# A change to a kernel

A Trainium2 kernel in raw Bass. Each change is traced through the code before it is run; then its result is given, and at the end why.

## The inputs

From the reference program:

~~~python
D_MODEL = 1024
BATCH = 1
SEQ = 256
DEPTH = 2
CTX_LEN = 256
GRID_W = 64
HEAD_DIM = 64
D_MIX = D_MODEL
SSD_WIDTH = 3 * D_MIX // 8
SSD_HEADS = SSD_WIDTH // HEAD_DIM
SSD_GROUPS = 2
SSD_STATE = 64
SSD_CHUNK = 128
HYENA_WIDTH = D_MIX // 4
HYENA_ORDER = 2
HYENA_BANDS = 16
HYENA_POS_DIM = 1 + 2 * HYENA_BANDS
HYENA_FILTER_HIDDEN = 64
MLSTM_WIDTH = D_MIX - SSD_WIDTH - HYENA_WIDTH
MLSTM_HEADS = MLSTM_WIDTH // HEAD_DIM
MLSTM_CHUNK = 128
SHORT_CONV = 3
N_GROUPS = 4
EXPERTS_PER_GROUP = 8
N_EXPERTS = N_GROUPS * EXPERTS_PER_GROUP
TOP_K_IN_GROUP = 2
EXPERT_HIDDEN = 256
N_MOD = 6
EPS = 1e-6
SSD_CONV_CH = SSD_WIDTH + 2 * SSD_GROUPS * SSD_STATE
IN_SIZES = (SSD_WIDTH, SSD_CONV_CH, 2 * SSD_HEADS, (HYENA_ORDER + 1) * HYENA_WIDTH,
            2 * MLSTM_WIDTH, MLSTM_WIDTH, MLSTM_WIDTH, 4 * MLSTM_HEADS)
IN_COLS = sum(IN_SIZES)
kernel_name = 'hybrid_ssd_hyena_mlstm_hmoe_dit'
~~~

The reference program's inputs, by name, type and shape:

~~~text
x: float32 [1, 256, 1024]
c: float32 [1, 1024]
ctx: float32 [1, 256, 1024]
c_ctx: float32 [1024]
w_mod: float32 [2, 1024, 6144]
b_mod: float32 [2, 6144]
norm1_w: float32 [2, 1024]
norm2_w: float32 [2, 1024]
w_in: float32 [2, 1024, 3364]
w_out: float32 [2, 1024, 1024]
ssd_conv_w: float32 [2, 3, 640]
ssd_conv_b: float32 [2, 640]
ssd_dt_bias: float32 [2, 2, 6]
ssd_a_log: float32 [2, 2, 6]
ssd_d: float32 [2, 6]
ssd_norm_w: float32 [2, 384]
hy_conv_w: float32 [2, 3, 768]
hy_conv_b: float32 [2, 768]
hy_pos_w1: float32 [2, 33, 64]
hy_pos_b1: float32 [2, 64]
hy_pos_w2: float32 [2, 64, 64]
hy_pos_b2: float32 [2, 64]
hy_pos_w3: float32 [2, 64, 1024]
hy_freq: float32 [2, 64]
hy_decay: float32 [2, 2, 2, 256]
hy_skip: float32 [2, 2, 256]
ml_conv_w: float32 [2, 3, 768]
ml_conv_b: float32 [2, 768]
ml_gate_b: float32 [2, 2, 2, 6]
ml_norm_w: float32 [2, 384]
grp_router_w: float32 [2, 1024, 4]
grp_router_b: float32 [2, 4]
exp_router_w: float32 [2, 1024, 32]
exp_router_b: float32 [2, 32]
moe_w_gate: float32 [2, 4, 8, 1024, 256]
moe_w_up: float32 [2, 4, 8, 1024, 256]
moe_w_down: float32 [2, 4, 8, 256, 1024]
final_norm_w: float32 [1024]
~~~

## The kernel

This version passes the check below. Parts that the changes do not touch are left out, as marked.

~~~python
from contextlib import ExitStack
import concourse.bass as bass
from concourse import mybir
import numpy as np
F32 = mybir.dt.float32
U32 = mybir.dt.uint32
I32 = mybir.dt.int32
BF16 = mybir.dt.bfloat16
ALU = mybir.AluOpType
ACT = mybir.ActivationFunctionType
AX = mybir.AxisListType
P = 128
D = 1024
KB = D // P
L = 256
DEPTH = 2
NT = 4
# ... lines 18 to 21 left out
MIXW = HEADS * HD
HYW = 256
# ... lines 24 to 36 left out
NEG = -1.0e30
MAGIC = 12582912.0
BANKS = 8
SLOTS = 4
# ... lines 41 to 50 left out
MORE_PRODUCTS, MORE_DVE = 4, 6
# ... lines 52 to 61 stand in the diff
    def tick(self, sem, *names, by=1):
        self.count[sem] = self.count.get(sem, 0) + by
        for n in names:
            self.at[n] = (sem, self.count[sem])
        return by
    def due(self, name):
        assert self.first or name in self.at, name
        sem, value = self.at.get(name, ("dve_done", 1000))
        return self.sems[sem], value
def build(nc, A, out, at, first):
    tally = Tally(at, first)
    tick, due = tally.tick, tally.due
    with ExitStack() as ctx:
        def sb(name, cols, dt=F32):
            return ctx.enter_context(nc.sbuf_tensor(name, [P, cols], dt))
        def sem(name):
            tally.sems[name] = ctx.enter_context(nc.semaphore(name))
# ... lines 79 to 84 stand in the diff
        route_in = [sem(f"route{l}_in") for l in range(DEPTH)]
        rows_in = [sem(f"rows{b}_in") for b in range(4)]
        rows_out = [sem(f"rows{b}_out") for b in range(2)]
        pairs_in = [sem(f"pairs{t}_in") for t in range(NT)]
        pool_done = sem("pool_done")
        more_pe = [sem(f"more_pe{l}") for l in range(DEPTH)]
        more_act = [sem(f"more_act{l}") for l in range(DEPTH)]
        more_dve = [sem(f"more_dve{l}") for l in range(DEPTH)]
        more_rows_in = [sem(f"more_rows{l}_in") for l in range(DEPTH)]
        more_rows_out = [sem(f"more_rows{l}_out") for l in range(DEPTH)]
        more_weights = [sem(f"more_weights{l}_in") for l in range(DEPTH)]
# ... lines 96 to 98 left out
        ident = sb("ident", P)
        ident16 = sb("ident16", P, BF16)
        ones = sb("ones", P)
        mask16 = sb("mask16", 2 * P, BF16)
        keep = sb("keep", 4 * P)
        dftc = sb("dftc", 2 * L)
# ... lines 105 to 110 left out
        iom = sb("iom", EXPERTS)
# ... lines 112 to 117 stand in the diff
        wg_raw = sb("wg_raw", KB * 36)
# ... lines 119 to 126 left out
        modc = sb("modc", DEPTH * 6 * KB * 2)
        ab = sb("ab", 4 * KB * 2)
        grow = sb("grow", 2 * D)
        small = sb("small", 64)
        xbc = sb("xbc", 5 * 512)
        qkT = sb("qkT", 6 * 512)
# ... lines 133 to 136 left out
        big = sb("big", 9 * 512)
# ... lines 138 to 140 left out
        ysum = sb("ysum", NT * MIXW)
# ... lines 142 to 147 left out
            print("sbuf left", nc.sbuf_bytes_remaining)
# ... lines 149 to 156 stand in the diff
        dftn_v = dftn[:, :].rearrange("p (q t f) -> p q t f", q=2, t=2)
# ... lines 158 to 163 stand in the diff
        wg_v = wg[:, :].rearrange("p (k y r) -> p k y r", k=KB, y=2)
        rw_v = rw[:, :].rearrange("p (k n) -> p k n", k=KB)
        x_v = x[:, :].rearrange("p (t d) -> p t d", t=NT)
        hT_v = hT[:, :].rearrange("p (k n) -> p k n", k=KB)
        yT_v = hT_v
        modc_v = modc[:, :].rearrange("p (l m k s) -> p l m k s", l=DEPTH, m=6, s=2)
        ab_v = ab[:, :].rearrange("p (n k s) -> p n k s", n=4, s=2)
# ... lines 171 to 201 left out
        decays = hfilt[:, 1024:1024 + 4 * HYW]
# ... lines 203 to 228 left out
        def _(sp):
            def weight(name, src, k):
# ... lines 231 to 236 left out
                with nc.allow_non_contiguous_dma(reason="rows of a kilobyte"):
                    sp.dma_start(slot_v(s, k)[:, :, 0:src.shape[-1]], src).then_inc(
                        slot_in[s], tick(f"slot{s}_in", ("load", name), by=16))
# ... lines 240 to 245 stand in the diff
                    sp.wait_ge(*due(("gcolp zero",)))
# ... lines 247 to 254 stand in the diff
                                ("hy_skip", 4)):
                    src = A[name][l]
                    src = src.rearrange("w (b c) -> (w b) c", c=P) if len(src.shape) == 2 else \
                        src.rearrange("(b c) -> b c", c=P)
                    fetch(g, prow[r:r + n, :], src)
                    r += n
                for d in range(2):
                    fetch(g, gcolp[32 * d:32 * d + HEADS, 0:1], A["ssd_dt_bias"][l, d].unsqueeze(1))
                    fetch(g, gcolp[64 + 32 * d:64 + 32 * d + HEADS, 0:1], A["ml_gate_b"][l, d, 1].unsqueeze(1))
                    fetch(g, gcolp[64 + 32 * d:64 + 32 * d + HEADS, 1:2], A["ml_gate_b"][l, d, 0].unsqueeze(1))
                    fetch(g, gcolp[32 * d:32 * d + HEADS, 2:3], A["ssd_a_log"][l, d].unsqueeze(1))
                win = A["w_in"][l].rearrange("(p k) n -> p k n", k=KB)
                fetch(g, wgr_v[:, :, 0:12], win[:, :, COL_DT:COL_DT + 12])
                fetch(g, wgr_v[:, :, 12:36], win[:, :, COL_G:COL_G + 24])
                fetch(g, rw_v[:, :, 0:4], A["grp_router_w"][l].rearrange("(p k) n -> p k n", k=KB))
                fetch(g, rw_v[:, :, 4:36], A["exp_router_w"][l].rearrange("(p k) n -> p k n", k=KB))
                fetch(g, rb[:, 0:4], A["grp_router_b"][l].partition_broadcast(P))
                fetch(g, rb[:, 4:36], A["exp_router_b"][l].partition_broadcast(P))
                fetch(g, ssdd[:, :], A["ssd_d"][l].partition_broadcast(P))
                fetch(g, w1[0:POS, :], A["hy_pos_w1"][l])
                fetch(g, w2[0:FH, :], A["hy_pos_w2"][l])
                fetch(g, w3[0:FH, :], A["hy_pos_w3"][l])
                for c, name in enumerate(("hy_pos_b1", "hy_pos_b2", "hy_freq")):
                    fetch(g, hcol[0:FH, c:c + 1], A[name][l].unsqueeze(1))
                fetch(g, decays,
                      A["hy_decay"][l].rearrange("e o c -> (e o c)").partition_broadcast(P))
            def modulation(l, n):
                wm = A["w_mod"][l].rearrange("(p k) n -> p k n", k=KB)
                weight(("mod", l, n), wm[:, :, 256 * n:256 * n + 256], KB)
            for l in range(DEPTH):
                t0 = 0 if l == 0 else 2
                if l == 0:
                    fetch("cond_in", cond_v[:, :, 0], A["c"][0].rearrange("(p k) -> p k", k=KB))
                    fetch("cond_in", cond_v[:, :, 1], A["c_ctx"].rearrange("(p k) -> p k", k=KB))
# ... lines 289 to 314 stand in the diff
                for who in ("pe", "act", "dve"):
# ... lines 316 to 324 stand in the diff
                for j in range(EXPERTS + EXTRA[l]):
# ... lines 326 to 365 left out
        def _(pe):
            def product(name):
                n = len(products)
                products.append(name)
                at[("bank", name)] = n % BANKS
                if n >= BANKS:
                    old = products[n - BANKS]
                    pe.wait_ge(*due(("read", old)))
                    if old[0] == "down":
                        pe.wait_ge(*due(("read left", old)))
                return banks[n % BANKS]
            def made(name, *also):
                return tick("pe_done", ("made", name), *also)
            def mm(o, a, b, s=True, e=True, **k):
                return nc.tensor.matmul(o, a, b, start=s, stop=e, **k)
            def slot(name, k):
                return slot_v(at[("slot", name)], k)
            def stage_end(l, stage):
                pe.drain().then_inc(pe_done, tick("pe_done", ("end", "pe", l, stage)))
# ... lines 385 to 419 stand in the diff
                        pe.wait_ge(*due(("xn", l, 1)))
# ... lines 421 to 426 stand in the diff
                    pe.wait_ge(*due(("wg", l)))
# ... lines 428 to 430 left out
                def filter_step(n):
                    if n == 0:
                        b = product(("hid1", l))
                        mm(b[0:FH, 0:L], w1[0:POS, :], feats[0:POS, :]).then_inc(pe_done, made(("hid1", l)))
                    elif n == 1:
                        b = product(("hid2", l))
                        pe.wait_ge(*due(("sin", l, 0)))
                        mm(b[0:FH, 0:L], w2[0:FH, :], hid_c[0:FH, :]).then_inc(pe_done, made(("hid2", l)))
                    elif n == 2:
                        for t in range(2):
                            for e in range(2):
                                b = product(("taps", l, t, e))
                                pe.wait_ge(*due(("sin", l, 1)))
                                mm(b[:, :], hid_c[0:FH, t * P:(t + 1) * P], w3[0:FH, 512 * e:512 * e + 512]).then_inc(pe_done, made(("taps", l, t, e)))
# ... lines 445 to 499 left out
                for c in range(NT):
# ... lines 501 to 508 left out
                    for blk in range(3):
# ... lines 510 to 516 stand in the diff
                    for q, r in enumerate((EX, ES, ND, RS)):
                        last = nc.tensor.transpose(b[:, q * P:(q + 1) * P], r[:, c * P:(c + 1) * P], ident[:, :])
# ... lines 519 to 521 left out
                mm(b[:, :], ones[:, :], MX).then_inc(pe_done, made(("dcb", l)))
                stage_end(l, "inproj")
                units = [(i, d, i if d == 0 else BACK[i]) for i in range(NT) for d in range(2)]
                def weights_of(u):
# ... lines 526 to 538 left out
                    for g in range(2):
                        b = product(("cb", l, u, g))
                        mm(b[:, 0:P], xbc_v[64 * g:64 * g + 64, 3, ck], xbc_v[64 * g:64 * g + 64, 4, ck]).then_inc(pe_done, made(("cb", l, u, g)))
# ... lines 542 to 547 left out
                def outputs_of(u):
                    i, d, c = units[u]
                    ck = slice(c * P, (c + 1) * P)
                    if c >= t0:
# ... lines 552 to 563 left out
                        if i > 0:
                            b = product(("yi", l, u))
                            pe.wait_ge(*due(("state", l, u - 2)))
                            mm(b[:, 0:384], xbc_v[:, 4, ck], sst_v[:, d, :]).then_inc(pe_done, made(("yi", l, u)))
# ... lines 568 to 585 left out
                for u in range(len(units)):
# ... lines 587 to 596 stand in the diff
                    for blk in range(3):
# ... lines 598 to 608 left out
                for o in range(2):
# ... lines 610 to 617 left out
                    for n, mat in enumerate((dftc_v[:, :, 0:P], dftn_v[:, 1, :, :], dftc_v[:, :, P:L],
                                             dfts_v[:, :, P:L])):
                        b = product(("zf", l, o, n))
                        pe.wait_ge(*due(("zt", l, o)))
# ... lines 622 to 629 stand in the diff
                        for s in streams:
                            for q in range(4):
                                inv = invc_v if q < 2 else invs_v
# ... lines 633 to 638 stand in the diff
                        b = product(("grow", l, 0, s, q))
                        pe.wait_ge(*due(("gdiag", l, 0, s)))
                        mm(b[:, :], ones[:, :], diag_v[s][:, 512 * q:512 * q + 512]).then_inc(pe_done, made(("grow", l, 0, s, q)))
                for q in range(4):
                    pe.wait_ge(*due(("load", ("wout", l, q))))
                for t in range(t0, NT):
                    for half in range(2):
                        b = product(("out", l, t, half))
                        for q in range(2):
                            w = slot(("wout", l, 2 * half + q), KB)
                            for k in range(KB):
                                last = mm(b[:, 256 * q:256 * q + 256], yT_v[:, k, t * P:(t + 1) * P], w[:, k, :],
                                          k == 0, k == KB - 1)
# ... lines 652 to 658 stand in the diff
                        pe.wait_ge(*due(("xn", l, 2)))
# ... lines 660 to 677 left out
                for s in streams:
                    for q in range(2):
                        b = product(("grow", l, 1, s, q))
                        pe.wait_ge(*due(("gdiag", l, 1, s)))
                        mm(b[:, :], ones[:, :], diag_v[s][:, 512 * q:512 * q + 512]).then_inc(pe_done, made(("grow", l, 1, s, q)))
                b = product(("rank", l))
                pe.wait_ge(*due((f"route{l}_in",)))
                pe.wait_ge(*due(("chosen", l)))
                for t in range(t0, NT):
                    for before in range(t0, t):
                        mm(b[:, 32 * t:32 * t + 32], ones[:, :], chosen_v[:, before, :], before == t0, False)
                    mm(b[:, 32 * t:32 * t + 32], tri, chosen_v[:, t, :], t == t0, True)
# ... lines 690 to 704 stand in the diff
# ... lines 705 to 776 left out
        def consumer(who, eng, sem_name):
            done = tally.sems[sem_name]
            def step(ins, *names):
                ins.then_inc(done, tick(sem_name, ("own", who), *names))
                eng.wait_ge(*due(("own", who)))
            def bank(name):
                return banks[at[("bank", name)]]
            def stage_end(l, stage):
                eng.drain().then_inc(done, tick(sem_name, ("end", who, l, stage)))
                for other in ("pe", "act", "dve"):
                    if other != who:
                        eng.wait_ge(*due(("end", other, l, stage)))
            return step, bank, stage_end
        @block.gpsimd
        def _(pool):
# ... lines 792 to 797 left out
            for l in range(DEPTH):
# ... lines 799 to 823 left out
                for u in range(4):
                    pool.wait_ge(rows_in[u], tally.count[f"rows{u}_in"])
# ... lines 826 to 840 left out
        def _(act):
            step, bank, stage_end = consumer("act", act, "act_done")
# ... lines 843 to 867 stand in the diff
                            act.wait_ge(*due(("x updated", l - 1, t)))
                        fn(hsum[:, 0:D], src[:, t, :], ACT.Square, ("ss", l, n, t), accum_out=small[:, t:t + 1])
                    act.wait_ge(*due(("rinv", l, n)))
# ... lines 871 to 876 stand in the diff
                    fn(hT_v[:, k, 0:L], b[:, 0:L], ACT.Identity, ("read", ("h1", l, k, 0)),
                       scale=ab_v[:, 0, k, 1:2], bias=ab_v[:, 1, k, 1:2])
# ... lines 879 to 883 left out
                act.wait_ge(*due(("decay", l)))
# ... lines 885 to 921 left out
                for c in range(NT):
                    act.wait_ge(*due(("made", ("xtok", l, c))))
                    b = bank(("xtok", l, c))
                    fn(xtok_v[:, c, :], b[:, :], ACT.Copy, ("read", ("xtok", l, c)))
# ... lines 926 to 932 stand in the diff
                    fn(cols_v[:, c, :, :], b[:, :], ACT.Copy, ("read", ("cols", l, c)))
# ... lines 934 to 954 left out
# ... lines 955 to 969 stand in the diff
# ... lines 970 to 984 left out
                for o in range(2):
                    for s in streams:
                        act.wait_ge(*due(("made", ("hz", l, o, s))))
                        b = bank(("hz", l, o, s))
# ... lines 989 to 996 stand in the diff
                        act.wait_ge(*due(("made", ("grow", l, 0, s, q))))
                        b = bank(("grow", l, 0, s, q))
                        fn(grow_v[:, s, :].rearrange("p (j k) -> p k j", k=KB)[:, 4 * q:4 * q + 4, :], b[:, :].rearrange(
# ... lines 1000 to 1006 stand in the diff
                        b = bank(("h2", l, k, 0))
                        fn(hT_v[:, k, 0:L], b[:, 0:L], ACT.Identity, ("read", ("h2", l, k, 0)),
# ... lines 1009 to 1015 left out
                for s in streams:
                    for q in range(2):
                        act.wait_ge(*due(("made", ("grow", l, 1, s, q))))
                        b = bank(("grow", l, 1, s, q))
                        fn(grow_v[:, s, :].rearrange("p (j k) -> p k j", k=KB)[:, 4 * q:4 * q + 4, :], b[:, :].rearrange(
                            "p (k j) -> p k j", k=4), ACT.Copy, ("read", ("grow", l, 1, s, q)), ("grow in", l, 1, s))
                act.wait_ge(*due(("r1", l)))
# ... lines 1023 to 1031 stand in the diff
                    if j >= 2:
# ... lines 1033 to 1045 left out
                with act.If(act.value_load(more_flag[0:1, :], min_val=0, max_val=MORE_ITEMS) != 0):
                    with act.Fori(0, MORE_ITEMS - EXTRA[l]) as i:
                        act.wait_ge(more_pe[l], i * MORE_PRODUCTS + 3)
                        nc.scalar.activation(sg_v[0:R, 0, :], banks[2][0:R, 0:EH], ACT.Silu).then_inc(more_act[l], 1)
            t0 = 2
            for t in range(2, NT):
                act.wait_ge(*due(("x updated", DEPTH - 1, t)))
# ... lines 1053 to 1056 left out
        def _(dve):
            step, bank, stage_end = consumer("dve", dve, "dve_done")
# ... lines 1059 to 1062 left out
            def tt(o, a, b, op, *names):
                step(V.tensor_tensor(o, a, b, op), *names)
            def stt(o, a, s, b, op0, op1, *names):
                step(V.scalar_tensor_tensor(o, a, s, b, op0, op1), *names)
            def copy(o, a, *names):
# ... lines 1068 to 1089 stand in the diff
                    two = two_v[t - t0]
                    dve.wait_ge(*due(("pairs", l, t)))
# ... lines 1092 to 1100 stand in the diff
                streams = range(0 if l == 0 else 1, 2)
# ... lines 1102 to 1123 stand in the diff
                    ts(small[:, 4:8], small[:, 0:4], 1.0 / width, EPS, MUL, ADD)
                    step(V.reciprocal(small[:, 4:8], small[:, 4:8]), n)
                def norm(n, first_tile):
                    for t in range(first_tile, NT):
                        dve.wait_ge(*due(("ss", l, n, t)))
                    rms(("rinv", l, n), None, None, D, None)
                    dve.wait_ge(*due(("rstd", l, n)))
# ... lines 1131 to 1136 stand in the diff
                    o = hT_v[:, k, L:2 * L]
                    i_ = b[:, 0:L]
                    if l % 2:
# ... lines 1140 to 1145 stand in the diff
                sp_in, na = t3, U
# ... lines 1147 to 1362 left out
                for u in range(len(units)):
                    prep(u)
# ... lines 1365 to 1372 stand in the diff
                    y, y3 = ys_v[:, t, :], ys_v[:, t, :].rearrange("p (h c) -> p h c", h=HEADS)
# ... lines 1374 to 1398 left out
                for t in range(t0, NT):
# ... lines 1400 to 1408 stand in the diff
                ns = len(streams)
                for o in range(2):
# ... lines 1411 to 1415 left out
                    for fb in range(2):
# ... lines 1417 to 1424 left out
                        tt(yr, yr, a, SUB)
# ... lines 1426 to 1433 stand in the diff
                        z = hy_v[:, c, n0:512]
                        ts(ht1[:, n0:512], b[:, n0:512], small[:, 44 + 2 * o + c:45 + 2 * o + c], None, MUL, None,
# ... lines 1436 to 1439 left out
                        if o == 1 and l % 2:
# ... lines 1441 to 1446 stand in the diff
                        tt(diag_v[s].rearrange("p (k j) -> p k j", k=KB),
                           ident[:, :].unsqueeze(1).broadcast_to([P, KB, P]),
                           modc_v[:, l, 3 * n + 2, :, 1 - s:2 - s].broadcast_to([P, KB, P]), MUL, ("gdiag", l, n, s))
                gate_diagonals(0)
                for t in range(t0, NT):
                    for half in range(2):
# ... lines 1453 to 1455 left out
                        dve.wait_ge(*due(("grow in", l, 0, t // 2)))
                        tt(ysum[:, 0:512], b[:, :], grow_v[:, t // 2, cs_], MUL, ("read", ("out", l, t, half)))
                        tt(x_v[:, t, cs_], x_v[:, t, cs_], ysum[:, 0:512], ADD)
# ... lines 1459 to 1465 stand in the diff
                    ts(hT_v[:, k, L:2 * L], b[:, 0:L], ab_v[:, 2, k, 0:1], ab_v[:, 3, k, 0:1], MUL, ADD,
# ... lines 1467 to 1522 left out
                dve.wait_ge(*due((f"route{l}_in",)))
# ... lines 1524 to 1545 left out
                for q in range(2):
                    dve.wait_ge(*due(("made", ("grow", l, 1, 1, q))))
                for y, share in enumerate((den, m2)):
# ... lines 1549 to 1555 left out
                       ALU.is_equal)
# ... lines 1557 to 1563 stand in the diff
                copy(weight_of[:, 0:ITEMS], b[:, 0:ITEMS])
# ... lines 1565 to 1579 left out
                step(V.tensor_reduce(experts_of, each, AX.X, ADD))
# ... lines 1581 to 1588 stand in the diff
                    if j >= 2:
# ... lines 1590 to 1647 left out
def constants():
# ... lines 1649 to 1651 left out
    mask = np.stack([np.where(s_gt_l, NEG, 0.0), np.where(s_gt_l.T, NEG, 0.0)], 1)
    keep = np.ones((P, 4, P), f4)
# ... lines 1654 to 1699 left out
~~~

## The check

Each version is built for the chip and then run in the instruction-level simulator with its race detector on. The run must end, and the outputs must be finite and agree with the reference within bounds. A version can fail by a data race, a semaphore race, a deadlock, NaN or inf, wrong values, a read of memory that it has not written, or a refusal by the build. The simulator fills memory that was never written with NaN and refuses most reads of bytes that still belong to an earlier tile.

## Change 1, to the kernel above

~~~diff
--- before.py
+++ after.py
@@ -52,10 +52,15 @@
 BACK = (1, 0, 3, 2)
 MOD_SLOTS = 6 * D // 256
 MOD_FIRST = range(2 * D // 256)
-MOD_INPROJ = MOD_FIRST.stop
-MOD_UNITS = [MOD_INPROJ + 1 + u for u in range(2 * NT)]
-MOD_FINAL = range(MOD_UNITS[-1] + 1, MOD_SLOTS - 4)
-MOD_HYENA = [range(MOD_SLOTS - 4, MOD_SLOTS - 2), range(MOD_SLOTS - 2, MOD_SLOTS)]
+def mods_during(l):
+    own = [(l, n) for n in range(MOD_FIRST.stop, MOD_SLOTS)]
+    return own + ([(l + 1, n) for n in MOD_FIRST] if l + 1 < DEPTH else [])
+def mods_of_unit(l, u):
+    return mods_during(l)[2 * u:2 * u + 2]
+def mods_of_hyena(l, o):
+    return mods_during(l)[4 * NT + 4 * o:4 * NT + 4 * o + 4]
+def vectors_after(parts):
+    return [(l, n // 4) for l, n in parts if n % 4 == 3]
 class Tally:
     def __init__(self, at, first):
         self.at, self.first, self.count, self.sems = at, first, {}, {}
@@ -79,6 +84,7 @@
             return tally.sems[name]
         pe_done, act_done, dve_done = sem("pe_done"), sem("act_done"), sem("dve_done")
         cond_in = sem("cond_in")
+        mod_bias_in, nw_in = sem("mod_bias_in"), [sem(f"nw{l}_in") for l in range(DEPTH)]
         consts_in, x_in, norm_in, out_written = sem("consts_in"), sem("x_in"), sem("norm_in"), sem("out_written")
         params_in = [sem(f"params{l}_in") for l in range(DEPTH)]
         slot_in = [sem(f"slot{s}_in") for s in range(MOE_SLOTS)]
@@ -112,6 +118,8 @@
         prow = sb("prow", P)
         pcol = sb("pcol", P)
         cond = sb("cond", 2 * KB)
+        condp = sb("condp", 32 * KB)
+        four = sb("four", 2)
         bmod = sb("bmod", DEPTH * 6 * KB)
         nw = sb("nw", 2 * KB)
         gcolp = sb("gcolp", 4)
@@ -149,8 +157,8 @@
         wg, w3 = xtok[:, :], ktok[:, 0:1024]
         cols, dcb = hT[:, 1536:1536 + NT * 4 * P], hT[:, 3584:3584 + NT * P]
         wx, wv = hT[:, 0:1158], big[:, 0:2 * 4 * 384]
-        def modrow(l, n):
-            return qkT[:, 0:512] if l and n in MOD_FIRST else grow[:, 3 * D // 2:2 * D]
+        def modrow(m):
+            return grow[:, m % 2 * D:m % 2 * D + D]
         mask_v = mask16[:, :].rearrange("p (d s) -> p d s", d=2)
         dftc_v = dftc[:, :].rearrange("p (t f) -> p t f", t=2)
         dfts_v = dfts[:, :].rearrange("p (t f) -> p t f", t=2)
@@ -158,6 +166,7 @@
         invc_v = invc[:, :].rearrange("p (b t) -> p b t", b=2)
         invs_v = invs[:, :].rearrange("p (b t) -> p b t", b=2)
         cond_v = cond[:, :].rearrange("p (k s) -> p k s", s=2)
+        condp_v = condp[:, :].rearrange("p (k s) -> p k s", k=KB)
         bmod_v = bmod[:, :].rearrange("p (l m k) -> p l m k", l=DEPTH, m=6)
         nw_v = nw[:, :].rearrange("p (n k) -> p n k", n=2)
         wgr_v = wg_raw[:, :].rearrange("p (k n) -> p k n", k=KB)
@@ -240,6 +249,9 @@
             def fetch(group, dst, src):
                 with nc.allow_non_contiguous_dma(reason="small parameters"):
                     sp.dma_start(dst, src).then_inc(tally.sems[group], tick(group, (group,), by=16))
+            def norm_weights(l):
+                fetch(f"nw{l}_in", nw_v[:, 0, :], A["norm1_w"][l].rearrange("(p k) -> p k", k=KB))
+                fetch(f"nw{l}_in", nw_v[:, 1, :], A["norm2_w"][l].rearrange("(p k) -> p k", k=KB))
             def parameters(l):
                 g = f"params{l}_in"
                 if l == 0:
@@ -247,8 +259,8 @@
                 else:
                     for who in ("pe", "act", "dve"):
                         sp.wait_ge(*due(("end", who, l - 1, "router")))
-                fetch(g, nw_v[:, 0, :], A["norm1_w"][l].rearrange("(p k) -> p k", k=KB))
-                fetch(g, nw_v[:, 1, :], A["norm2_w"][l].rearrange("(p k) -> p k", k=KB))
+                if l:
+                    norm_weights(l)
                 r = 0
                 for name, n in (("ssd_conv_w", 15), ("ssd_conv_b", 5), ("hy_conv_w", 18), ("hy_conv_b", 6),
                                 ("ml_conv_w", 18), ("ml_conv_b", 6), ("ssd_norm_w", 3), ("ml_norm_w", 3),
@@ -289,26 +301,27 @@
                     fetch("cond_in", ident[:, :], A["const_ident"])
                     for n in MOD_FIRST[:SLOTS]:
                         modulation(0, n)
-                    for name, t in (("mask", big[:, 0:2 * P]), ("keep", keep), ("dftc", dftc),
+                    fetch("x_in", x_v[:, 0:2, :], A["ctx"][0].rearrange("(t p) d -> p t d", p=P))
+                    fetch("x_in", x_v[:, 2:4, :], A["x"][0].rearrange("(t p) d -> p t d", p=P))
+                    for layer in range(DEPTH):
+                        fetch("mod_bias_in", bmod_v[:, layer], A["b_mod"][layer].rearrange("(m p k) -> p m k", m=6, k=KB))
+                    norm_weights(0)
+                    for n in MOD_FIRST[SLOTS:]:
+                        modulation(0, n)
+                    parameters(0)
+                    for name, t in (("mask", ysum[:, 0:2 * P]), ("keep", keep), ("dftc", dftc),
                                     ("dfts", dfts), ("dftn", dftn), ("invc", invc), ("invs", invs),
                                     ("tcol", tcol), ("iom", iom)):
                         fetch("consts_in", t[:, :], A["const_" + name])
                     fetch("consts_in", feats[0:POS, :], A["const_feats"])
-                    for layer in range(DEPTH):
-                        fetch("consts_in", bmod_v[:, layer], A["b_mod"][layer].rearrange("(m p k) -> p m k", m=6, k=KB))
-                    fetch("x_in", x_v[:, 0:2, :], A["ctx"][0].rearrange("(t p) d -> p t d", p=P))
-                    fetch("x_in", x_v[:, 2:4, :], A["x"][0].rearrange("(t p) d -> p t d", p=P))
-                    for n in MOD_FIRST[SLOTS:]:
-                        modulation(0, n)
-                    parameters(0)
                 win = A["w_in"][l].rearrange("(p k) n -> p k n", k=KB)
                 for name, c0, n in (("qk", COL_QK, 768), ("xbc", COL_XBC, 640), ("v", COL_V, 384),
                                     ("z", COL_Z, 384), ("o", COL_O, 384), ("hy", COL_HY, 768)):
                     for q in range((n + 255) // 256):
                         w = min(256, n - 256 * q)
                         weight((name, l, q), win[:, :, c0 + 256 * q:c0 + 256 * q + w], KB)
-                for n in range(MOD_FIRST.stop, MOD_SLOTS):
-                    modulation(l, n)
+                for part in mods_during(l):
+                    modulation(*part)
                 wo = A["w_out"][l].rearrange("(k p) n -> p k n", p=P)
                 for q in range(4):
                     weight(("wout", l, q), wo[:, :, 256 * q:256 * q + 256], KB)
@@ -316,9 +329,6 @@
                     sp.wait_ge(*due(("end", who, l, "hyena")))
                 for name, dst in (("tri", tri), ("iota", iota), ("items", items), ("pair_no", pair_no)):
                     fetch(f"route{l}_in", dst, A["const_" + name])
-                if l + 1 < DEPTH:
-                    for n in MOD_FIRST:
-                        modulation(l + 1, n)
                 wgt = A["moe_w_gate"][l].rearrange("g e (p k) f -> (g e) p k f", k=KB)
                 wup = A["moe_w_up"][l].rearrange("g e (p k) f -> (g e) p k f", k=KB)
                 wdn = A["moe_w_down"][l].rearrange("g e (f p) d -> (g e) p f d", p=P)
@@ -385,35 +395,32 @@
                 pe.wait_ge(*due(("end", "act", l, stage)))
                 pe.wait_ge(*due(("end", "dve", l, stage)))
             def modulation(l, n):
-                m, q = n // 4, n % 4
                 b = product(("mod", l, n))
                 pe.wait_ge(*due(("load", ("mod", l, n))))
                 w = slot(("mod", l, n), KB)
                 for k in range(KB):
-                    last = mm(b[0:2, 0:256], cond_v[:, k, :], w[:, k, :], k == 0, k == KB - 1)
+                    g = k % 4
+                    last = mm(b[32 * g:32 * g + 32, 0:256], condp_v[:, k, :], w[:, k, :], k < 4, k >= 4)
                 last.then_inc(pe_done, made(("mod", l, n), ("used", ("mod", l, n))))
-                if q % 2:
-                    b = product(("modc", l, m, q // 2))
-                    pe.wait_ge(*due(("modrow", l, n)))
-                    for k in range(KB):
-                        last = nc.tensor.transpose(b[0:64, 2 * k:2 * k + 2], modrow(l, n)[0:2, k::KB], ident[0:2, 0:2])
-                    last.then_inc(pe_done, made(("modc", l, m, q // 2)))
-            def next_mods(part):
-                if l + 1 < DEPTH:
-                    for n in MOD_FIRST[2 * part:2 * part + 2]:
-                        modulation(l + 1, n)
+            def mod_vector(l, m):
+                b = product(("modc", l, m))
+                pe.wait_ge(*due(("modrow", l, 4 * m + 3)))
+                for k in range(KB):
+                    for h in range(2):
+                        last = mm(b[64 * h:64 * h + 64, 2 * k:2 * k + 2], modrow(m)[:, 512 * h + k:512 * h + 512:KB], four[:, :])
+                last.then_inc(pe_done, made(("modc", l, m)))
             for l in range(DEPTH):
                 t0 = 0 if l == 0 else 2
                 n0 = t0 * P
                 if l == 0:
                     pe.wait_ge(*due(("cond_in",)))
                     pe.wait_ge(*due(("cond",)))
+                    pe.wait_ge(*due(("four",)))
                     for n in MOD_FIRST:
                         modulation(l, n)
-                b = product(("pcol", l))
-                pe.wait_ge(*due((f"params{l}_in",)))
-                nc.tensor.transpose(b[:, 0:78], prow[0:78, :], ident[0:78, 0:78]).then_inc(pe_done, made(("pcol", l)))
-                stage_end(l, "mod")
+                        if n == 5:
+                            mod_vector(l, 0)
+                    mod_vector(l, 1)
                 for k in range(KB):
                     for s in range(2):
                         b = product(("h1", l, k, s))
@@ -421,6 +428,9 @@
                         for t in range(2):
                             last = nc.tensor.transpose(b[:, t * P:(t + 1) * P], xn_v[:, 2 * s + t, k::KB], ident[:, :])
                         last.then_inc(pe_done, made(("h1", l, k, s)))
+                b = product(("pcol", l))
+                pe.wait_ge(*due((f"params{l}_in",)))
+                nc.tensor.transpose(b[:, 0:78], prow[0:78, :], ident[0:78, 0:78]).then_inc(pe_done, made(("pcol", l)))
                 stage_end(l, "norm1")
                 for y in range(2):
                     b = product(("gates", l, y))
@@ -510,7 +520,6 @@
                         last = nc.tensor.transpose(b[:, blk * P:(blk + 1) * P], qk_v[:, 3 + blk, c * P:(c + 1) * P],
                                                    ident[:, :])
                     last.then_inc(pe_done, made(("ktok", l, c)))
-                modulation(l, MOD_INPROJ)
                 for c in range(NT):
                     b = product(("cols", l, c))
                     pe.wait_ge(*due(("rows", l)))
@@ -587,10 +596,14 @@
                     if u + 1 < len(units):
                         weights_of(u + 1)
                     outputs_of(u)
-                    modulation(l, MOD_UNITS[u])
+                    if u:
+                        for vector in vectors_after(mods_of_unit(l, u - 1)):
+                            mod_vector(*vector)
+                    for part in mods_of_unit(l, u):
+                        modulation(*part)
+                for vector in vectors_after(mods_of_unit(l, u)):
+                    mod_vector(*vector)
                 stage_end(l, "units")
-                for n in MOD_FINAL:
-                    modulation(l, n)
                 for t in range(t0, NT):
                     b = product(("yst", l, t))
                     pe.wait_ge(*due(("ssd out", l, t)))
@@ -622,8 +635,8 @@
                         for t in range(2):
                             last = mm(b[:, n0:512], mat[:, t, :], zt_v[:, t, n0:512], t == 0, t == 1)
                         last.then_inc(pe_done, made(("zf", l, o, n)))
-                    for n in MOD_HYENA[o]:
-                        modulation(l, n)
+                    for part in mods_of_hyena(l, o):
+                        modulation(*part)
                     for c in range(2):
                         b = product(("yt", l, o, c))
                         pe.wait_ge(*due(("yf", l, o)))
@@ -633,6 +646,8 @@
                                 last = mm(b[:, s * L:(s + 1) * L], yf_v[:, q, s * L + c * P:s * L + (c + 1) * P],
                                           inv[:, q % 2, :], q == 0, q == 3)
                         last.then_inc(pe_done, made(("yt", l, o, c)))
+                    for vector in vectors_after(mods_of_hyena(l, o)):
+                        mod_vector(*vector)
                 stage_end(l, "hyena")
                 for s in streams:
                     for q in range(2):
@@ -652,7 +667,6 @@
                         used = [("used", ("wout", l, q)) for q in range(4)] if (t, half) == (NT - 1, 1) else []
                         last.then_inc(pe_done, made(("out", l, t, half), *used))
                 stage_end(l, "outproj")
-                next_mods(0)
                 for k in range(KB):
                     for s in streams:
                         b = product(("h2", l, k, s))
@@ -690,15 +704,12 @@
                 for t in range(t0, NT):
                     last = mm(b[:, P:P + 32], ones[:, :], chosen_v[:, t, :], t == t0, t == NT - 1)
                 last.then_inc(pe_done, made(("rank", l)))
-                next_mods(1)
-                next_mods(2)
                 b = product(("tables", l))
                 combos = [y * NT + t for y in range(2) for t in range(t0, NT)]
                 for n in combos:
                     pe.wait_ge(*due(("one-hot", l, n // NT)))
                     last = mm(b[:, 0:3 * ITEMS], slot_hot[:, n, :], item_hot[:, n, :, :], n == combos[0], n == combos[-1])
                 last.then_inc(pe_done, made(("tables", l)))
-                next_mods(3)
                 stage_end(l, "router")
                 R, items_now = ITEM_ROWS, EXPERTS + EXTRA[l]
                 def gathered(j):
@@ -843,25 +854,22 @@
             def fn(o, i, f, *names, **k):
                 step(nc.scalar.activation(o, i, f, **k), *names)
             act.wait_ge(*due(("cond_in",)))
-            fn(cond[:, :], cond[:, :], ACT.Silu, ("cond",))
+            act.wait_ge(*due(("condp zero",)))
+            act.wait_ge(*due(("small ones",)))
+            fn(condp_v[:, :, 0:2], cond_v[:, :, :], ACT.Silu, ("cond",))
             def mod_rows(l, n):
                 act.wait_ge(*due(("made", ("mod", l, n))))
-                if n % 2 == 0 and (l, n) != (0, 0):
-                    pl, pn = (l, n - 2) if n else (l - 1, MOD_SLOTS - 2)
-                    act.wait_ge(*due(("made", ("modc", pl, pn // 4, pn % 4 // 2))))
-                fn(modrow(l, n)[0:2, 256 * (n % 2):256 * (n % 2) + 256], bank(("mod", l, n))[0:2, 0:256], ACT.Copy,
+                if n % 4 == 0 and (l, n) not in ((0, 0), (0, 4)):
+                    old = 6 * l + n // 4 - 2
+                    act.wait_ge(*due(("made", ("modc", old // 6, old % 6))))
+                fn(modrow(n // 4)[:, 256 * (n % 4):256 * (n % 4) + 256], bank(("mod", l, n))[:, 0:256], ACT.Copy,
                    ("read", ("mod", l, n)), ("modrow", l, n))
-            def next_rows(part):
-                if l + 1 < DEPTH:
-                    for n in MOD_FIRST[2 * part:2 * part + 2]:
-                        mod_rows(l + 1, n)
             for l in range(DEPTH):
                 t0 = 0 if l == 0 else 2
                 n0 = t0 * P
                 if l == 0:
-                    for n in MOD_FIRST:
+                    for n in MOD_FIRST[:SLOTS]:
                         mod_rows(l, n)
-                stage_end(l, "mod")
                 def square_sums(n, src):
                     for t in range(t0 if n != 1 else 0, NT):
                         if n == 1 and l:
@@ -871,6 +879,10 @@
                     fn(small[:, 4:8], small[:, 4:8], ACT.Sqrt, ("rstd", l, n))
                 act.wait_ge(*due(("x_in",)))
                 square_sums(1, x_v)
+                if l == 0:
+                    for n in MOD_FIRST[SLOTS:]:
+                        mod_rows(l, n)
+                act.wait_ge(*due(("ab", l, 0)))
                 for k in range(KB):
                     act.wait_ge(*due(("made", ("h1", l, k, 0))))
                     b = bank(("h1", l, k, 0))
@@ -926,7 +938,6 @@
                     act.wait_ge(*due(("made", ("ktok", l, c))))
                     b = bank(("ktok", l, c))
                     fn(ktok_v[:, c, :], b[:, 0:384], ACT.Copy, ("read", ("ktok", l, c)))
-                mod_rows(l, MOD_INPROJ)
                 for c in range(NT):
                     act.wait_ge(*due(("made", ("cols", l, c))))
                     b = bank(("cols", l, c))
@@ -955,15 +966,14 @@
                 for u in range(len(units)):
                     if u + 1 < len(units):
                         segments(u + 1)
-                    mod_rows(l, MOD_UNITS[u])
+                    for part in mods_of_unit(l, u):
+                        mod_rows(*part)
                 stage_end(l, "units")
                 for t in range(t0, NT):
                     act.wait_ge(*due(("gated", l, t)))
                     fn(wv[:, 0:384], ys_v[:, t, :], ACT.Square, ("ssq", l, t), accum_out=small[:, t:t + 1])
                 act.wait_ge(*due(("rinv", l, 3)))
                 fn(small[:, 4:8], small[:, 4:8], ACT.Sqrt, ("rstd", l, 3))
-                for n in MOD_FINAL:
-                    mod_rows(l, n)
                 act.wait_ge(*due(("rinv", l, 4)))
                 fn(small[:, 12:12 + 6 * NT], small[:, 12:12 + 6 * NT], ACT.Sqrt, ("rstd", l, 4))
                 for t in range(t0, NT):
@@ -989,8 +999,8 @@
                         names = [("zt", l, o)] if s == 1 else []
                         fn(zt_v[:, :, s * L:(s + 1) * L], b[:, :].rearrange("p (t c) -> p t c", t=2), ACT.Copy,
                            ("read", ("hz", l, o, s)), *names)
-                    for n in MOD_HYENA[o]:
-                        mod_rows(l, n)
+                    for part in mods_of_hyena(l, o):
+                        mod_rows(*part)
                 stage_end(l, "hyena")
                 for s in streams:
                     for q in range(2):
@@ -1000,7 +1010,6 @@
                             "p (k j) -> p k j", k=4), ACT.Copy, ("read", ("grow", l, 0, s, q)), ("grow in", l, 0, s))
                 stage_end(l, "outproj")
                 square_sums(2, x_v)
-                next_rows(0)
                 if l == 0:
                     for k in range(KB):
                         act.wait_ge(*due(("made", ("h2", l, k, 0))))
@@ -1023,9 +1032,6 @@
                 fn(otok[:, 0:16], otok[:, 0:16], ACT.Exp, ("r2", l))
                 act.wait_ge(*due(("r3", l)))
                 fn(otok[:, 16:20], otok[:, 16:20], ACT.Exp, ("r4", l))
-                next_rows(1)
-                next_rows(2)
-                next_rows(3)
                 stage_end(l, "router")
                 R, items_now = ITEM_ROWS, EXPERTS + EXTRA[l]
                 def left_half(j):
@@ -1068,22 +1074,21 @@
                 step(V.tensor_copy(o, a), *names)
             MUL, ADD, SUB, MAX, MIN = ALU.mult, ALU.add, ALU.subtract, ALU.max, ALU.min
             step(V.memset(gcolp[:, :], 0.0), ("gcolp zero",))
+            step(V.memset(condp[:, :], 0.0), ("condp zero",))
+            step(V.memset(small[:, :], 1.0), ("small ones",))
             step(V.memset(ones[:, :], 1.0))
             dve.wait_ge(*due(("cond_in",)))
-            dve.wait_ge(*due(("consts_in",)))
+            step(V.tensor_reduce(four[:, :], ident[:, :].rearrange("p (g c) -> p c g", g=4)[:, 0:2, :], AX.X, ADD), ("four",))
             copy(ident16[:, :], ident[:, :])
-            copy(mask16[:, :], big[:, 0:2 * P])
             step(V.memset(vaug[:, :], 1.0))
             step(V.memset(sst[:, :], 0.0))
             step(V.memset(cst[:, :], 0.0))
-            step(V.memset(small[:, :], 1.0))
             step(V.memset(hT[:, :], 0.0))
-            def mod_columns(l, n):
-                m, h = n // 4, n % 4 // 2
-                r = slice(64 * h, 64 * h + 64)
-                dve.wait_ge(*due(("made", ("modc", l, m, h))))
-                tt(modc_v[r, l, m, :, :], bank(("modc", l, m, h))[0:64, 0:16].rearrange("p (k s) -> p k s", s=2),
-                   bmod_v[r, l, m, :].unsqueeze(2).broadcast_to([64, KB, 2]), ADD, ("read", ("modc", l, m, h)))
+            def mod_columns(l, m):
+                dve.wait_ge(*due(("mod_bias_in",)))
+                dve.wait_ge(*due(("made", ("modc", l, m))))
+                tt(modc_v[:, l, m, :, :], bank(("modc", l, m))[:, 0:16].rearrange("p (k s) -> p k s", s=2),
+                   bmod_v[:, l, m, :].unsqueeze(2).broadcast_to([P, KB, 2]), ADD, ("read", ("modc", l, m)))
             def residual(l):
                 t0 = 0 if l == 0 else 2
                 for t in range(t0, NT):
@@ -1092,9 +1097,6 @@
                     tt(two[:, 0, :], two[:, 0, :], two[:, 1, :], ADD)
                     tt(two[:, 0, :], two[:, 0, :], grow_v[:, t // 2, :], MUL)
                     tt(x_v[:, t, :], x_v[:, t, :], two[:, 0, :], ADD, ("x done", l), ("x updated", l, t))
-            def next_columns(part):
-                if l + 1 < DEPTH:
-                    mod_columns(l + 1, 2 * part + 1)
             for l in range(DEPTH):
                 t0 = 0 if l == 0 else 2
                 n0 = t0 * P
@@ -1102,22 +1104,7 @@
                 def modulators(n):
                     stt(ab_v[:, 2 * n, :, :], modc_v[:, l, 3 * n + 1, :, :], 1.0,
                         nw_v[:, n, :].unsqueeze(2).broadcast_to([P, KB, 2]), ADD, MUL)
-                    copy(ab_v[:, 2 * n + 1, :, :], modc_v[:, l, 3 * n, :, :], ("ab", l))
-                if l == 0:
-                    for n in MOD_FIRST[1::2]:
-                        mod_columns(l, n)
-                dve.wait_ge(*due((f"params{l}_in",)))
-                dve.wait_ge(*due(("made", ("pcol", l))))
-                b = bank(("pcol", l))
-                copy(pcol[:, 0:78], b[:, 0:78], ("read", ("pcol", l)))
-                stt(decays, decays, -1.0, decays, MUL, MAX, ("decay", l))
-                step(V.memset(wg, 0.0))
-                for d in range(2):
-                    copy(wg_v[:, :, 0, 32 * d:32 * d + 6], wgr_v[:, :, 6 * d:6 * d + 6])
-                    copy(wg_v[:, :, 1, 64 + 32 * d:70 + 32 * d], wgr_v[:, :, 12 + 12 * d:18 + 12 * d])
-                    copy(wg_v[:, :, 0, 64 + 32 * d:70 + 32 * d], wgr_v[:, :, 18 + 12 * d:24 + 12 * d], ("wg", l))
-                modulators(0)
-                stage_end(l, "mod")
+                    copy(ab_v[:, 2 * n + 1, :, :], modc_v[:, l, 3 * n, :, :], ("ab", l, n))
                 if l:
                     residual(l - 1)
                 def rms(n, src, cols_, width, tiles, name=None):
@@ -1131,6 +1118,11 @@
                     for t in range(first_tile, NT):
                         ts(xn_v[:, t, :], x_v[:, t, :], small[:, 4 + t:5 + t], None, MUL, None, ("xn", l, n))
                 norm(1, 0)
+                if l == 0:
+                    for m in range(2):
+                        mod_columns(l, m)
+                dve.wait_ge(*due((f"nw{l}_in",)))
+                modulators(0)
                 for k in range(KB):
                     dve.wait_ge(*due(("made", ("h1", l, k, 1))))
                     b = bank(("h1", l, k, 1))
@@ -1140,6 +1132,19 @@
                         o = o.rearrange("p (w r) -> p r w", r=ROWS)
                         i_ = i_.rearrange("p (r w) -> p r w", r=ROWS)
                     ts(o, i_, ab_v[:, 0, k, 0:1], ab_v[:, 1, k, 0:1], MUL, ADD, ("read", ("h1", l, k, 1)))
+                dve.wait_ge(*due((f"params{l}_in",)))
+                dve.wait_ge(*due(("made", ("pcol", l))))
+                b = bank(("pcol", l))
+                copy(pcol[:, 0:78], b[:, 0:78], ("read", ("pcol", l)))
+                stt(decays, decays, -1.0, decays, MUL, MAX, ("decay", l))
+                step(V.memset(wg, 0.0))
+                for d in range(2):
+                    copy(wg_v[:, :, 0, 32 * d:32 * d + 6], wgr_v[:, :, 6 * d:6 * d + 6])
+                    copy(wg_v[:, :, 1, 64 + 32 * d:70 + 32 * d], wgr_v[:, :, 12 + 12 * d:18 + 12 * d])
+                    copy(wg_v[:, :, 0, 64 + 32 * d:70 + 32 * d], wgr_v[:, :, 18 + 12 * d:24 + 12 * d], ("wg", l))
+                if l == 0:
+                    dve.wait_ge(*due(("consts_in",)))
+                    copy(mask16[:, :], ysum[:, 0:2 * P])
                 stage_end(l, "norm1")
                 dve.wait_ge(*due(("made", ("gates", l, 0))))
                 b = bank(("gates", l, 0))
@@ -1365,8 +1370,11 @@
                     if u + 1 < len(units):
                         scores(u + 1)
                     combine(u)
-                    if MOD_UNITS[u] % 2:
-                        mod_columns(l, MOD_UNITS[u])
+                    if u:
+                        for vector in vectors_after(mods_of_unit(l, u - 1)):
+                            mod_columns(*vector)
+                for vector in vectors_after(mods_of_unit(l, u)):
+                    mod_columns(*vector)
                 stage_end(l, "units")
                 fin = big[:, 512:896]
                 for t in range(t0, NT):
@@ -1400,9 +1408,6 @@
                     h3 = hs_v[:, t, :].rearrange("p (h c) -> p h c", h=HEADS)
                     tt(h3, h3, small[:, 12 + 6 * t:18 + 6 * t].unsqueeze(2).broadcast_to([P, HEADS, HD]), MUL)
                     tt(hs_v[:, t, :], hs_v[:, t, :], o_v[:, t, :], MUL, ("ml out", l, t))
-                for n in MOD_FINAL:
-                    if n % 2:
-                        mod_columns(l, n)
                 stage_end(l, "final")
                 step(V.memset(small[:, 60:61], 0.0), ("hy z", l, 0))
                 n = 512 - n0
@@ -1426,8 +1431,6 @@
                         tt(a, zr, filt(2 + fb), MUL, ("read", ("zf", l, o, 2 * fb)))
                         tt(c_, zi, filt(4 if fb == 0 else 1), MUL, ("read", ("zf", l, o, 2 * fb + 1)))
                         tt(yi, a, c_, ADD, *([("yf", l, o)] if fb == 1 else []))
-                    for n in MOD_HYENA[o][1::2]:
-                        mod_columns(l, n)
                     for c in range(2):
                         dve.wait_ge(*due(("made", ("yt", l, o, c))))
                         b = bank(("yt", l, o, c))
@@ -1441,6 +1444,8 @@
                             dst = dst.rearrange("p (r w) -> p w r", r=ROWS)
                             a, g_ = (q.rearrange("p (w r) -> p w r", r=ROWS) for q in (a, g_))
                         tt(dst, a, g_, MUL, ("hy z", l, o + 1))
+                    for vector in vectors_after(mods_of_hyena(l, o)):
+                        mod_columns(*vector)
                 stage_end(l, "hyena")
                 def gate_diagonals(n):
                     for s in streams:
@@ -1459,7 +1464,6 @@
                 stage_end(l, "outproj")
                 modulators(1)
                 norm(2, t0)
-                next_columns(0)
                 for k in range(KB):
                     dve.wait_ge(*due(("made", ("h2", l, k, 1))))
                     b = bank(("h2", l, k, 1))
@@ -1557,7 +1561,6 @@
                     tt(hot[:, :, 1, :], hot[:, :, 0, :], wide(pair_no[:, t0:NT], ITEMS), MUL)
                     tt(hot[:, :, 2, :], hot[:, :, 0, :], wide(pair_no[:, n], ITEMS), MUL)
                     tt(hot[:, :, 0, :], hot[:, :, 0, :], wide(share[:, t0:NT], ITEMS), MUL, ("one-hot", l, y))
-                next_columns(1)
                 dve.wait_ge(*due(("made", ("tables", l))))
                 b = bank(("tables", l))
                 step(V.memset(weight_of, 0.0))
@@ -1581,8 +1584,6 @@
                 copy(more_expert, experts_of)
                 ts(upto[:, 31:32], upto[:, 31:32], -1.0 * EXTRA[l], 0.0, ADD, MAX)
                 copy(more_flag, upto[:, 31:32])
-                next_columns(2)
-                next_columns(3)
                 stage_end(l, "router")
                 R2, items_now = ITEM_ROWS, EXPERTS + EXTRA[l]
                 def rows_columns(j):
~~~

### Trace

1. Inventory of the hunks.
- Constants: `mods_during`, `mods_of_unit`, `mods_of_hyena` and `vectors_after` replace the fixed MOD_* schedule.
- Semaphores `mod_bias_in` and `nw{l}_in` are new. New SBUF: `condp` (256 fp32 columns) and `four` (2).
- `modrow(m)` is now half of `grow`, on 128 partitions.
- SP: norm weights, biases and x come earlier, constants later, and the mask lands in `ysum`. Next-layer mods load before `wout`.
- PE: modulation writes four 32-partition groups, and `mod_vector` multiplies by `four`. `pcol` moves after h1, and stage "mod" is gone.
- ACT: Silu goes into `condp`, and `mod_rows` is rescheduled.
- DVE: memsets are reordered, `four` is added, `mod_columns` covers a whole vector, and `ab` is named per n. pcol, wg and the mask copy move after h1. The router-stage mods are removed.

2. Schedule coverage. For l=0 `mods_during` gives (0,8)..(0,23), then (1,0)..(1,7), which is 24. Units u=0..7 take entries 0..15: u=0 takes 8,9; u=3 takes 14,15; u=7 takes 22,23. Hyena o=0 takes (1,0..3) and o=1 takes (1,4..7). For l=1 there are 16 entries and the hyena slices are empty. Each vector m has n=4m+3 exactly once. Vectors (l,2..5) fall due after u=1,3,5,7, and the last is taken after the loop. PE and DVE call the same list, so every vector is both made and read.

3. Modulation arithmetic. `b[32 * g:32 * g + 32, 0:256]` with g = k % 4 has k=0..3 starting and k=4..7 stopping. Does one start clear another group's bits? The Trainium skill's PSUM page puts the zero region at bank × 32-partition quadrant, and each g owns one quadrant, so the open groups are independent. All matmuls use 128 rows, so no two row tiles meet in a bank. They complete in program order, so the increment on k=7 covers the others. M=32 comes from `condp_v[:, k, :]`, where columns 2..31 are zeroed by the memset, so all 128 partitions are written before ACT reads `[:, 0:256]`.

4. `four`. `ident` viewed as p c g with g=4 and c=32, sliced to c=0,1 and reduced over g, gives [128, 2], with 1 where p % 32 == c. The contraction sums rows c, 32+c, 64+c and 96+c, which are exactly the four partial sums. The stationary slice `512 * h + k:512 * h + 512:KB` has 64 elements for k=0 and for k=7. Column 512h+8j+k lands on partition 64h+j, at k, which matches "(m p k)" of the bias. Every small matmul starts its own group and nothing accumulates later, so clearing bits loses nothing. DVE reads `[:, 0:16]`: 8 k × 2 columns, both halves written.

5. First-use order at start. `condp` is zeroed under ("condp zero",) and ACT waits for it and for `cond_in`. `small` gets its ones under ("small ones",), also awaited before ACT's accumulators. PE waits for `("cond",)` and `("four",)`, and `four` follows DVE's `cond_in` wait, where `ident` was fetched. Biases are read after `mod_bias_in`, and norm weights after `nw{l}_in`. `due` for a DMA group holds the group's total (64 for the biases only if more fetches existed).

6. Correction to step 5: `mod_bias_in` has two fetches, total 32. `nw{l}_in` also has two. Both waits use the final total. Layer 1's `nw` write comes after the end of layer 0's router, and the last reader, `modulators(1)`, is before that.

7. Start-up deadlock? ACT does rows 0..3, the squares (which need DVE's rinv), then rows 4..7, then waits ("ab",0,0). DVE does norm, `mod_columns` 0 and 1, then the modulators. PE products are mod0..5 in banks 0..5, modc0 in bank 6, mod6 in 7, mod7 in 0, modc1 in 1, and h1 from bank 2. PE's modc0 needs row 3, and mod7 needs only the read of mod0. modc1 needs row 7, which ACT writes before the ab wait. h1 product 14 reuses bank 6 and needs DVE's modc0 read, which precedes DVE's h1 loop. SP's mods 4..7 need slots freed by mods 0..3, and then the parameters and constants follow. DVE waits for both only after h1. No cycle.

8. Is `grow` overwritten while still needed? `old = 6 * l + n // 4 - 2` gives (0,8): vector (0,0); (0,16), u=4: (0,2), made at PE u=2; (0,20), u=6: (0,3), made at u=4. (1,0) gives (0,4), made at u=6, and (1,4) gives (0,5), made after the loop. Parity matches each time. The gate rows enter `grow` after stage "hyena", when PE has finished both next-layer vectors. `residual(0)` reads `grow` on DVE before layer 1's norm1 end, and ACT writes rows only in the units. Any other view over `grow[:, 0:1536]` would lie in lines left out; that stays unseen.

9. Unit cycle. At unit u PE's vector of u-1 needs ACT's rows of u-1, which come after `segments(u)`. DVE reads that vector after `combine(u)`, whose products PE issued before it. In the hyena the order is zf×4, mod×4, yt×2, modc. yt0 reuses zf0's bank, already read for yf. In o=1, mod1 reuses modc's bank, and DVE reads modc at the end of o=0. This closes.

10. Removed "mod" stage. In layer 0 ACT writes hT only after ("ab",0,0), which follows DVE's `memset(hT)`. In layer 1 ACT's squares wait for "x updated", and PE's h1 for "xn". DVE's xn writes follow `residual`, which waits for the pair rows. The ab read in h2 is ordered by modulators(1), norm, xn, then PE. The wg memset follows all h1 transposes. w3, wg and the constants already had to survive norm1 in the passing order, so late arrival meets no writer there. The mask in `ysum` is copied before stage norm1 ends, and the printed norm1 code writes `hsum` and `xn_v`, not `ysum`.

11. Weight ring. Before, layer 0 had 8+15+16+4+8 = 51 loads ahead of the experts; now 8+15+24+4 = 51. PE's order (mods, then wout) matches SP's. wout waits only for mods consumed before the hyena ends, and SP waits for that end afterwards.

12. Operands and space. Partition starts are 0/32/64/96 and 0/64, ACT reads PSUM into SBUF, and DVE reduces SBUF: all legal. The two new tensors hold 1032 bytes per partition; the total cannot be formed.

13. Weighing. No fault follows from the printed lines. The riskiest new access is ACT's 128-partition write into all of `grow`, closed on its known users by the `made modc old` wait, the hyena stage end and layer 1's norm1 end. What remains is an unseen view of `grow`, an unseen wait on an old name, and space. The forecast is a pass.

Verdict before the run: it passes the check (chance of passing: 77 in 100).

### Result

The version passed the check. It also gave the right result on a Trainium2 chip.

## Why change 1 passed

A near version failed with a data race:

~~~text
RaceCondition: Single-core race (core 0)
WRITE(small) without proper synchronization with prior op WRITE(small) which is DVE instruction #9, but this WRITE is only synchronized with DVE instructions through #4.
Prior Instruction I-9577 : DVE Memset wait:S[dve_done]>=8 out=[dt.float32@small_set:[[64, 128], [1, 64]]] mode=Const constant=1065353216  update:S[dve_done]++1
Current Instruction I-7816 : ACT Activation wait:S[x_in]>=32 out=[dt.float32@hsum_set:[[1536, 128], [1, 1024]], dt.float32@small_set:[[64, 128], [1, 1]]] in=[dt.float32@x_set:[[4096, 128], [1, 1024]], 0, 1, 0] func=ActivationFunctionType.Square  update:S[act_done]++1
~~~

From that version to this one:

~~~diff
--- before.py
+++ after.py
@@ -856,4 +856,5 @@
             act.wait_ge(*due(("cond_in",)))
             act.wait_ge(*due(("condp zero",)))
+            act.wait_ge(*due(("small ones",)))
             fn(condp_v[:, :, 0:2], cond_v[:, :, :], ACT.Silu, ("cond",))
             def mod_rows(l, n):
@@ -1075,4 +1076,5 @@
             step(V.memset(gcolp[:, :], 0.0), ("gcolp zero",))
             step(V.memset(condp[:, :], 0.0), ("condp zero",))
+            step(V.memset(small[:, :], 1.0), ("small ones",))
             step(V.memset(ones[:, :], 1.0))
             dve.wait_ge(*due(("cond_in",)))
@@ -1082,5 +1084,4 @@
             step(V.memset(sst[:, :], 0.0))
             step(V.memset(cst[:, :], 0.0))
-            step(V.memset(small[:, :], 1.0))
             step(V.memset(hT[:, :], 0.0))
             def mod_columns(l, m):
~~~

The weakest place is the initial `step(V.memset(small[:, :], 1.0))`. In the passing kernel `stage_end(l, "mod")` stood between it and ACT's squares, since ACT waited there for DVE's end mark. The change removes that stage, and ACT's `x_in` wait says nothing about DVE.

In the near version the memset stood after `four`, `ident16`, `vaug`, `sst` and `cst`. Counting from `gcolp`, it is DVE instruction 9, as in the message. `four` is instruction 4. ACT was ordered only that far, because it waits for ("made", ("mod", l, n)) and PE first waits for `("four",)`. The Square with `accum_out=small[:, t:t + 1]` therefore met an unordered memset, which could overwrite a sum with 1.0.

Here the memset is instruction 3, carries `("small ones",)`, and ACT waits for that name before its Silu, so every later ACT write is behind it. The moved memset would also be ordered through `four`, now instruction 5, so the explicit wait is likely not the only cover (that mixture was not run).

The rule comes from the message and the Trainium skill's architecture page: engines run in parallel and are ordered only through semaphores.

The trace in hindsight. Step 5 decided it: "`small` gets its ones under ("small ones",), also awaited before ACT's accumulators". Step 10 covered other accesses that the removed stage had ordered, but did not name `small` there.

Step 5's "64 for the biases only if more fetches existed" is not false but leaves out the real total: `DEPTH` is 2, so two fetches give 32, as step 6 says. Step 7 is false in "mod7 needs only the read of mod0": PE also waits for `("load", ("mod", l, n))`.

Steps 8 and 12 left the unseen views of `grow` and the space total open; the pass settles both for this build and run. Step 9's bank count for the second hyena round rests partly on left-out lines.

To carry over. When a change removes an all-engine stage end, list each initial memset before it and each later writer on another engine, and find for each pair a remaining wait that reaches at least the memset's own semaphore count, chains through PE included.
